# A change to a kernel

A Trainium2 kernel in Tile. Each change is traced through the code before it is run; then its result is given, and at the end why.

## The inputs

From the reference program:

~~~python
D_MODEL = 1024
BATCH = 1
SEQ = 512
DEPTH = 1
HEAD_DIM = 64
FOX_HEADS = 8
MOBA_HEADS = 8
FOX_WIDTH = FOX_HEADS * HEAD_DIM
MOBA_WIDTH = MOBA_HEADS * HEAD_DIM
ROPE_DIM = HEAD_DIM // 4
ROPE_THETA = 500000.0
FOX_Q_BLOCK = 128
FOX_FORGET_BIAS = 2.0
MOBA_BLOCK = 256
MOBA_TOPK = 3
MOBA_Q_CHUNK = 32
RMS_EPS = 1e-6
IN_SPLITS = (FOX_WIDTH, FOX_WIDTH, FOX_WIDTH, FOX_WIDTH,
             MOBA_WIDTH, MOBA_WIDTH, MOBA_WIDTH, MOBA_WIDTH,
             D_MODEL, D_MODEL, FOX_HEADS)
IN_WIDTH = 4 * FOX_WIDTH + 4 * MOBA_WIDTH + 2 * D_MODEL + FOX_HEADS
kernel_name = "fox_moba_gated_hybrid"
_drawn_inputs = setup_inputs
def setup_inputs(seed: int = 0) -> dict:
    key = jax.random.key(seed)
    ks = jax.random.split(key, 12)
    f32 = jnp.float32
    x = jax.random.normal(ks[0], (BATCH, SEQ, D_MODEL), f32)
    norm_g = 1.0 + 0.02 * jax.random.normal(ks[1], (DEPTH, D_MODEL), f32)
    w_in = jax.random.normal(ks[2], (DEPTH, D_MODEL, IN_WIDTH), f32) * D_MODEL ** -0.5
    b_f = FOX_FORGET_BIAS + 0.1 * jax.random.normal(ks[3], (DEPTH, FOX_HEADS), f32)
    b_gate = 0.02 * jax.random.normal(ks[4], (DEPTH, 2, D_MODEL), f32)
    fox_q_g = 1.0 + 0.02 * jax.random.normal(ks[5], (DEPTH, HEAD_DIM), f32)
    fox_k_g = 1.0 + 0.02 * jax.random.normal(ks[6], (DEPTH, HEAD_DIM), f32)
    moba_q_g = 1.0 + 0.02 * jax.random.normal(ks[7], (DEPTH, HEAD_DIM), f32)
    moba_k_g = 1.0 + 0.02 * jax.random.normal(ks[8], (DEPTH, HEAD_DIM), f32)
    w_fox = jax.random.normal(ks[9], (DEPTH, FOX_WIDTH, D_MODEL), f32) * FOX_WIDTH ** -0.5
    w_moba = jax.random.normal(ks[10], (DEPTH, MOBA_WIDTH, D_MODEL), f32) * MOBA_WIDTH ** -0.5
    w_out = jax.random.normal(ks[11], (DEPTH, D_MODEL, D_MODEL), f32) * D_MODEL ** -0.5
    return {"x": x, "norm_g": norm_g, "w_in": w_in, "b_f": b_f, "b_gate": b_gate,
            "fox_q_g": fox_q_g, "fox_k_g": fox_k_g, "moba_q_g": moba_q_g,
            "moba_k_g": moba_k_g, "w_fox": w_fox, "w_moba": w_moba, "w_out": w_out}
def setup_inputs(seed=0):
    import zlib
    import numpy as np
    out = dict(_drawn_inputs(seed))
    spreads = {}
    factors = {'norm_g': 8.0,
     'b_f': 6.431,
     'b_gate': 8.0,
     'fox_q_g': 8.0,
     'fox_k_g': 8.0,
     'moba_q_g': 8.0,
     'moba_k_g': 8.0}
    for name, (base, spread) in spreads.items():
        noise = np.random.default_rng([zlib.crc32(name.encode()), seed]).standard_normal(out[name].shape)
        drawn = base * np.exp(spread * noise) if base else spread * noise
        out[name] = __import__('jax').numpy.asarray(drawn.astype(out[name].dtype))
    for name, factor in factors.items():
        out[name] = (out[name] * factor).astype(out[name].dtype)
    return out
~~~

## The kernel

This version passes the check below. Parts that the changes do not touch are left out, as marked.

~~~python
from contextlib import ExitStack
import concourse.bass as bass
import concourse.tile as tile
from concourse import mybir
from concourse._compat import with_exitstack
F32 = mybir.dt.float32
F32R = mybir.dt.float32r
AF = mybir.ActivationFunctionType
OP = mybir.AluOpType
AX = mybir.AxisListType
P = 128
S = 512
D = 1024
NT = S // P
KT = D // P
HD = 64
CW = 256
EPS = 1e-6
NEG = -3.0e38
WARM = 9
WR = 4
C_NG, C_BG, C_FQ, C_FK, C_MQ, C_MK, C_BF, C_GQ, C_GK, C_END = 0, 8, 24, 25, 26, 27, 28, 36, 52, 68
@with_exitstack
def fox_moba_kernel(ctx: ExitStack, tc, xT, x, w_in, w_fl, w_fox, w_moba, w_out, cst, rope, out):
    nc = tc.nc
    V, A, G, T = nc.vector, nc.scalar, nc.gpsimd, nc.tensor
    con = ctx.enter_context(tc.tile_pool(name="con", bufs=1))
    sb = ctx.enter_context(tc.tile_pool(name="sb", bufs=1))
    dr = ctx.enter_context(tc.tile_pool(name="dr", bufs=1, space=bass.MemoryType.DRAM))
    ps = ctx.enter_context(tc.tile_pool(name="ps", bufs=1, space=bass.MemoryType.PSUM))
    stage = {}
    def enter(name):
        if stage:
            stage.pop("guard").__exit__(None, None, None)
        stage["guard"] = tc.tile_pool(name=name, bufs=1, reuse_waits="tile")
        stage["pool"] = stage["guard"].__enter__()
    def t2(tag, bufs, name, shape=(P, 512), dt=F32):
        pool = stage["pool"] if tag in ("qs", "pt", "pc", "ys") else sb
        return pool.tile(list(shape), dt, name=name, tag=tag, bufs=bufs)
    def pst(tag, bufs, name):
        return ps.tile([P, 512], F32, name=name, tag=tag, bufs=bufs)
# ... lines 42 to 45 left out
    XT, RAW = {}, {}
    def first_loads():
        def xt(eng, k):
            XT[k] = t2("y", 15, f"xt{k}")
            eng.dma_start(out=XT[k], in_=xT[:, k, :])
        def w(k0, k1):
            hf = k0 // 4
            if hf not in RAW:
                RAW[hf] = sb.tile([P, 4, CW], F32, name=f"wr_fqa{hf}", tag="wr", bufs=WR)
            nc.sync.dma_start(out=RAW[hf][:, k0 - 4 * hf:k1 - 4 * hf], in_=w_in[0, :, k0:k1, :])
# ... lines 56 to 73 left out
    warm = t2("u", 4, "warm", (P, P), dt=F32R)
    V.memset(warm.bitcast(F32), 0.0)
    wsc = t2("u", 4, "wsc", (P, 2))
# ... lines 77 to 81 left out
    G.memset(ones, 1.0)
    G.affine_select(ident, ones, pattern=[[1, P]], compare_op=OP.is_equal, fill=0.0,
                    base=0, channel_multiplier=-1)
    G.affine_select(triU, ones, pattern=[[1, P]], compare_op=OP.is_ge, fill=0.0,
                    base=0, channel_multiplier=-1)
    G.memset(mask, 0.0)
    G.affine_select(mask[:, 384:512], mask[:, 384:512], pattern=[[-1, P]], compare_op=OP.is_ge,
                    fill=NEG, base=0, channel_multiplier=1)
    def last_on(engine):
        return next(i for i in reversed(nc.cur_bb.bb.instructions) if i.engine == engine)
    def behind(engine=mybir.EngineType.DVE):
        return tc.issue_after(last_on(engine))
    Gh = con.tile([P, KT, S], F32R, name="Gh")
    Gl = con.tile([P, KT, S], F32R, name="Gl")
    Z = {}
    def split_x(*ks):
        for k in ks:
            Z[k] = [stage["pool"].tile([P, S], F32R, name=f"Z{hl}{k}") for hl in "hl"]
            for c in (slice(0, 256), slice(256, S)) if k == 0 else (slice(0, S),):
                xt = XT[k][:, c]
                zh, zl = (z[:, c] for z in Z[k])
                A.activation(zh, xt, AF.Copy, scale=col(C_NG + k))
# ... lines 104 to 115 stand in the diff
        nc.sync.dma_start(out=raw, in_=w_in[c0 // CW, :, 4 * hf:4 * hf + 4, :])
        hi, lo = split(raw, CW, f"{name}{hf}")
        f = wfl[:, 4 * hf:4 * hf + 4, :]
        A.activation(hi[:, :, CW:264], f, AF.Copy)
        V.tensor_tensor(out=lo[:, :, CW:264], in0=f, in1=hi[:, :, CW:264].bitcast(F32), op=OP.subtract)
        chunks.setdefault(name, []).append((hi, lo))
    def first_split(hf, between):
        raw = RAW[hf]
        hi = sb.tile([P, 4, 264], F32R, name=f"wh_fqa{hf}", tag="wh", bufs=4)
        lo = sb.tile([P, 4, 264], F32R, name=f"wl_fqa{hf}", tag="wl", bufs=4)
        for q, xs in enumerate(between):
            k = slice(2 * q, 2 * q + 2) if hf else slice(max(q, 2 * q - 2), max(q + 1, 2 * q))
            if hf == 0 and q < 2:
                with behind():
                    V.tensor_copy(hi[:, k, :CW], raw[:, k])
            else:
                A.activation(hi[:, k, :CW], raw[:, k], AF.Copy)
            with behind():
                V.tensor_tensor(out=lo[:, k, :CW], in0=raw[:, k], in1=hi[:, k, :CW].bitcast(F32), op=OP.subtract)
            split_x(*xs)
        chunks.setdefault("fqa", []).append((hi, lo))
    COLS = {}
    off = 0
    for nm in ("fq", "fk", "fv", "fz", "mq", "mk", "mv", "mz"):
        for hfn in ("a", "b"):
            COLS[nm + hfn] = off
            off += CW
    for nm in ("ga", "gb"):
# ... lines 144 to 156 stand in the diff
                preps[done["preps"]]()
# ... lines 158 to 163 stand in the diff
            group(name)
            return
        if name == "WO":
            group_o()
            return
        w, n, cnt = ((w_fox, int(name[2]), 1) if name[:2] == "wf" else (w_moba, int(name[2]), 1) if name[:2] == "wm"
# ... lines 170 to 180 stand in the diff
    mm = con.tile([P, NT], F32, name="mm")
    r = con.tile([P, NT], F32, name="r")
    e2 = con.tile([P, NT], F32, name="e2")
    mh = con.tile([P, 8], F32, name="mh")
    def x_stats():
        G.memset(mh, -0.5)
        for t in range(NT):
            for hf in range(2):
                xt = t2("u", 4, f"x{t}{hf}") if t == NT - 1 else t2("y", 15, f"x{t}{hf}")
                nc.sync.dma_start(out=xt, in_=x[t * P:(t + 1) * P, hf * 512:(hf + 1) * 512])
                A.activation(xt, xt, AF.Square, accum_out=ms2[:, t, hf:hf + 1])
        V.tensor_add(mm, ms2[:, :, 0], ms2[:, :, 1])
        V.tensor_scalar(mm, mm, 1.0 / D, EPS, op0=OP.mult, op1=OP.add)
        V.tensor_scalar(e2, mm, EPS, None, op0=OP.mult)
        G.tensor_tensor(out=r, in0=mm, in1=mh[:, :NT], op=OP.pow)
    rbc = con.tile([P, S], F32, name="rbc")
    def norm_row():
# ... lines 198 to 200 left out
        A.activation(rbc, p, AF.Copy)
    def normalise(*ks):
        for k in ks:
            V.scalar_tensor_tensor(XT[k], XT[k], col(C_NG + k), rbc, op0=OP.mult, op1=OP.mult)
            A.activation(Gh[:, k, :], XT[k], AF.Copy)
            V.tensor_tensor(out=Gl[:, k, :], in0=XT[k], in1=Gh[:, k, :].bitcast(F32), op=OP.subtract)
    HT = S // 2
    S_dram = [dr.tile([4, P, 4, HT], F32, name=f"s_dram{hl}") for hl in "hl"]
    S_AT = {"S3": 0, "S2": 1, "S1": 2, "S4": 3}
    SB = []
    def make_sums(k):
        def tl(tag, dt=F32):
            return t2("y", 15, f"sum_{tag}", dt=dt)
# ... lines 214 to 216 left out
        s3, s2, s1, s4 = f0[:, 0:HT], f0[:, HT:S], f1[:, 0:HT], f1[:, HT:S]
        for o, x, y, op in ((s3, a[:, 0:HT], a[:, HT:S], OP.subtract), (s1, a[:, HT:S], b[:, HT:S], OP.add),
                            (s2, s1, a[:, 0:HT], OP.subtract), (s4, b[:, 0:HT], s2, OP.subtract)):
            V.tensor_tensor(out=o, in0=x, in1=y, op=op)
        for i, f in enumerate((f0, f1)):
            hl = [tl("sh", F32R), tl("sl", F32R)]
            A.activation(hl[0], f, AF.Copy)
            V.tensor_tensor(out=hl[1], in0=f, in1=hl[0].bitcast(F32), op=OP.subtract)
            out.extend((d[2 * i:2 * i + 2, :, k, :].rearrange("s p t -> p s t"),
                        t.bitcast(F32).rearrange("p (s t) -> p s t", t=HT)) for d, t in zip(S_dram, hl))
# ... lines 227 to 230 left out
    def load_sums():
        for i in range(4):
            SB.append([stage["pool"].tile([P, 4, HT], F32R, name=f"S{i}{hl}") for hl in "hl"])
            for d, t in zip(S_dram, SB[i]):
                nc.gpsimd.dma_start(out=t.bitcast(F32), in_=d[i])
    def left(what, k):
        if what[0] == "S":
            return [x[:, k] for x in SB[S_AT[what]]]
        t, kk = int(what[1]) - 1, 4 * (int(what[2]) - 1) + k
        return [x[:, kk, t * HT:(t + 1) * HT] for x in (Gh, Gl)]
# ... lines 241 to 246 left out
    def unit_mm(p, name, t, hfs=(0, 1), first=True, last=True):
        n = 264 if name == "fka" else CW
        for hf in hfs:
            hi, lo = chunks[name][hf]
            for k in range(4):
                kk = 4 * hf + k
                st = slice(t * P, (t + 1) * P)
                T.matmul(p[:, :n], Gh[:, kk, st], hi[:, k, :n], start=(kk == 0), stop=False)
                T.matmul(p[:, :n], Gh[:, kk, st], lo[:, k, :n], start=False, stop=False)
                T.matmul(p[:, :n], Gl[:, kk, st], hi[:, k, :n], start=False, stop=(kk == KT - 1))
    def evac_qk(p, name, t):
        if name not in QN:
            QN[name] = sb.tile([P, NT, CW], F32, name=f"qn_{name}", tag="qk", bufs=4)
        A.activation(QN[name][:, t, :], p[:, :CW], AF.Copy)
        if name == "fka":
            V.scalar_tensor_tensor(xf[:, t, :], p[:, CW:264], r[:, t:t + 1], col(C_BF, 8),
                                   op0=OP.mult, op1=OP.add)
        if t % 2:
            norm_qk(name, slice(t - 1, t + 1))
            if name[0] == "m":
                do_rope(name, slice(t - 1, t + 1))
    def norm_qk(name, ts):
        qn = QN[name][:, ts, :]
        sq = t2("u", 4, "sq", (P, 2, CW))
        ss = sb.tile([P, 2, 4], F32, name="ss", tag="ss", bufs=4)
        ff = sb.tile([P, 2, 4], F32, name="ff", tag="ff", bufs=4)
        A.activation(sq, qn, AF.Square)
        V.tensor_reduce(out=ss, in_=sq.rearrange("p t (h d) -> p t h d", d=HD), axis=AX.X, op=OP.add)
        if name in ("fqa", "fka"):
            V.scalar_tensor_tensor(ss, ss, 1.0 / HD, e2[:, ts, None].to_broadcast([P, 2, 4]), op0=OP.mult, op1=OP.add)
        else:
            V.tensor_scalar(ss, ss, 1.0 / HD, EPS, op0=OP.mult, op1=OP.add)
        f2 = ff.rearrange("p t h -> p (t h)")
        G.tensor_tensor(out=f2, in0=ss.rearrange("p t h -> p (t h)"), in1=mh, op=OP.pow)
        q3 = qn.rearrange("p t (h d) -> p (t h) d", d=HD)
        G.tensor_tensor(out=q3, in0=q3, in1=f2[:, :, None].to_broadcast([P, 8, HD]), op=OP.mult)
    def evac_v(p, name, t):
        if name not in VT:
            VT[name] = sb.tile([P, NT, 4, P], F32R, name=f"v_{name}", tag="v", bufs=2)
        v = VT[name]
        pv = p[:, :CW].rearrange("p (h d) -> p h d", d=HD)
        A.activation(v[:, t, :, 0:HD], pv, AF.Copy)
        V.tensor_tensor(out=v[:, t, :, HD:P], in0=pv, in1=v[:, t, :, 0:HD].bitcast(F32), op=OP.subtract)
# ... lines 290 to 302 left out
    def do_rope(name, ts):
# ... lines 304 to 307 left out
        G.tensor_tensor(out=ra, in0=qn[:, :, :, 0:16],
                        in1=tab[:, ts, None, 0:16].to_broadcast([P, 2, 4, 16]), op=OP.mult)
        G.tensor_tensor(out=rb[:, :, :, 0:8], in0=qn[:, :, :, 8:16],
                        in1=tab[:, ts, None, 16:24].to_broadcast([P, 2, 4, 8]), op=OP.mult)
        G.tensor_tensor(out=rb[:, :, :, 8:16], in0=qn[:, :, :, 0:8],
                        in1=tab[:, ts, None, 24:32].to_broadcast([P, 2, 4, 8]), op=OP.mult)
        G.tensor_tensor(out=qn[:, :, :, 0:16], in0=ra, in1=rb, op=OP.add)
    def first_qk(name, tags):
        banks = [pst(tg, n, f"{name}_{i}") for i, (tg, n) in enumerate(tags)]
        n = 264 if name == "fka" else CW
        for kk in range(KT):
            hi, lo = chunks[name][kk // 4]
            k = kk % 4
            for t in range(NT):
                st = slice(t * P, (t + 1) * P)
                T.matmul(banks[t][:, :n], Z[kk][0][:, st], hi[:, k, :n], start=(kk == 0), stop=False)
                T.matmul(banks[t][:, :n], Z[kk][0][:, st], lo[:, k, :n], start=False, stop=False)
                T.matmul(banks[t][:, :n], Z[kk][1][:, st], hi[:, k, :n], start=False, stop=(kk == KT - 1))
# ... lines 326 to 335 left out
    def tr_mm(p, name, c):
        cc = slice(c * P, (c + 1) * P)
        for hf in range(2):
            hi, lo = chunks[name][hf]
            for k in range(4):
                kk = 4 * hf + k
                gh, gl = Z[kk] if name[0] == "f" else (Gh[:, kk, :], Gl[:, kk, :])
                T.matmul(p, hi[:, k, cc], gh, start=(kk == 0), stop=False)
                T.matmul(p, hi[:, k, cc], gl, start=False, stop=False)
                T.matmul(p, lo[:, k, cc], gh, start=False, stop=(kk == KT - 1))
    ZS = {}
    def unit_z(name, c):
        def go():
            p = (tp if name == "fzb" else pj)(f"pz_{name}{c}")
            tr_mm(p, name, c)
            z = t2("y", 15, f"zs_{name}{c}")
            s = t2("y", 15, "sg") if name == "mzb" else t2("u", 4, "sg")
            if name[0] == "f":
                V.tensor_tensor(out=z, in0=p, in1=rbc, op=OP.mult)
                A.activation(s, z, AF.Tanh, scale=0.5)
                V.scalar_tensor_tensor(z, s, 1.0, z, op0=OP.add, op1=OP.mult)
            else:
                A.activation(s, p, AF.Tanh, scale=0.5)
                V.scalar_tensor_tensor(z, s, 1.0, p, op0=OP.add, op1=OP.mult)
            ZS[name[0], 2 * (name[2] == "b") + c] = z
        return go
    LR = con.tile([64, S], F32R, name="LR")
    KLt, Q2t = {}, {}
    def zero_kl():
        for o in range(2):
            Q2t[o] = stage["pool"].tile([P, S], F32R, name=f"Q2{o}")
        for b in range(2):
            for o in range(2):
                KLt.setdefault(o, []).append(stage["pool"].tile([P, S], F32R, name=f"KL{o}{b}"))
        for o in range(2):
            rows = slice(HD, P) if o == 0 else slice(0, HD)
            for tl in KLt[o] + [Q2t[o]]:
                G.memset(tl[rows, :].bitcast(F32), 0.0)
    FG = []
    def forget_exp():
# ... lines 376 to 378 left out
        V.tensor_scalar(na, f2, -1.0, None, op0=OP.mult)
        V.tensor_tensor(out=na, in0=na, in1=f2, op=OP.min)
        A.activation(e, na, AF.Exp)
    def forget():
# ... lines 383 to 386 left out
        V.tensor_scalar(d, e, 2.0, None, op0=OP.add)
        V.reciprocal(d, d)
        V.tensor_tensor(out=s, in0=e, in1=d, op=OP.mult)
        V.tensor_tensor(out=s2, in0=s, in1=s, op=OP.mult)
        V.tensor_scalar(acc, s2, 1.0 / 17, None, op0=OP.mult)
        for k in (15, 13, 11, 9, 7, 5, 3):
            V.scalar_tensor_tensor(acc, acc, 1.0 / k, s2, op0=OP.add, op1=OP.mult)
        V.scalar_tensor_tensor(acc, acc, 1.0, s, op0=OP.add, op1=OP.mult)
        V.tensor_scalar(lf, f2, 0.0, None, op0=OP.min)
        V.scalar_tensor_tensor(lf, acc, -2.0, lf, op0=OP.mult, op1=OP.add)
        l3 = lf.rearrange("p (t h) -> p t h", h=8)
        V.memset(pre[:, 0, :], 0.0)
        for t in range(1, NT):
            V.tensor_tensor(out=pre[:, t, :], in0=pre[:, t - 1, :], in1=l3[:, t - 1, :], op=OP.add)
# ... lines 401 to 406 left out
        V.tensor_scalar(c8, pc[:, :n].rearrange("p (t h) -> p t h", h=8), 8.0, None, op0=OP.mult)
        V.tensor_copy(ch, c8)
        V.tensor_tensor(out=cl, in0=c8, in1=ch.bitcast(F32), op=OP.subtract)
        c4 = t2("u", 4, "c4", (P, NT, 64))
        V.memset(c4[:, :, 0:16], 1.0)
        V.memset(c4[:, :, 48:64], 1.0)
        V.tensor_copy(c4[:, :, 16:24], ch.bitcast(F32))
        V.tensor_copy(c4[:, :, 24:32], cl.bitcast(F32))
        V.tensor_scalar(c4[:, :, 32:40], ch.bitcast(F32), -1.0, None, op0=OP.mult)
        V.tensor_scalar(c4[:, :, 40:48], cl.bitcast(F32), -1.0, None, op0=OP.mult)
        pl = tp("p_LR")
        for t in range(NT):
            T.transpose(pl[:64, t * P:(t + 1) * P], c4[:, t, :], ident)
        A.activation(LR, pl[:64, :], AF.Copy)
    def moba_begin():
        for o in range(2):
# ... lines 423 to 435 stand in the diff
    R_dram = dr.tile([16, NT, P], F32, name="r_dram")
    def attn_group(br, half, gq, gk):
        fox = br == "f"
        qn, kn = QN[f"{br}q{half}"], QN[f"{br}k{half}"]
        hb = 4 * (half == "b") + (0 if fox else 8)
        last = br + half == "mb"
        direct = br + half != "fa"
        st = {}
        def Tr(pr):
            def go():
                pq, pk = tp("p_qT"), tp("p_kT")
                for t in range(NT):
                    T.transpose(pq[:, t * P:(t + 1) * P], qn[:, t, pr * P:(pr + 1) * P], ident)
                for t in range(NT):
                    T.transpose(pk[:, t * P:(t + 1) * P], kn[:, t, pr * P:(pr + 1) * P], ident)
                for o in range(2):
                    h = 2 * pr + o
                    me, ot = (slice(0, HD), slice(HD, P)) if o == 0 else (slice(HD, P), slice(0, HD))
                    qs = t2("qs", 4, "QS", dt=F32R)
                    kh = t2("qs", 4, "KH", dt=F32R)
                    kl = KLt[o][pr]
                    A.activation(qs[me, :], pq[me, :], AF.Copy, scale=gq[me, :])
                    V.scalar_tensor_tensor(qs[ot, :], pq[me, :], gq[me, :], qs[me, :].bitcast(F32),
                                           op0=OP.mult, op1=OP.subtract)
                    A.activation(kh[me, :], pk[me, :], AF.Copy, scale=gk[me, :])
                    if direct:
                        A.activation(kh[ot, :], pk[me, :], AF.Copy, scale=gk[me, :])
                    else:
                        nc.scalar.dma_start(out=kh[ot, :].bitcast(F32), in_=kh[me, :].bitcast(F32))
                    V.scalar_tensor_tensor(kl[me, :], pk[me, :], gk[me, :], kh[me, :].bitcast(F32),
                                           op0=OP.mult, op1=OP.subtract)
                    q2 = qs
                    if fox:
                        q2 = Q2t[o]
                        lr = slice(HD, HD + 4) if o == 0 else slice(0, 4)
# ... lines 471 to 473 left out
                        if direct:
# ... lines 475 to 477 left out
                    st[h] = (qs, kh, kl, q2)
            return go
        def Aa(h):
            def go():
                qs, kh, kl, q2 = st[h]
                hh = hb + h
                pts = []
                for i in range(NT):
                    n = P * (i + 1)
                    lg = pst("lg", 2, "lg")
                    qt = slice(i * P, (i + 1) * P)
                    T.matmul(lg[:, :n], qs[:, qt], kh[:, :n], start=True, stop=False)
                    T.matmul(lg[:, :n], q2[:, qt], kl[:, :n], start=False, stop=True)
                    pt = stage["pool"].tile([P, n], F32, name=f"p{i}", tag=f"p{i}", bufs=2)
                    V.tensor_tensor_reduce(pt, lg[:, :n], mask[:, 512 - n:512], -0.125, 3.0e38,
                                           op0=OP.add, op1=OP.min, accum_out=mkn[:, hh, i:i + 1])
                    A.activation(pt, pt, AF.Exp, bias=mkn[:, hh, i:i + 1], scale=-1.0,
                                 accum_out=rs[:, hh, i:i + 1])
                    pts.append(pt)
                st[h] = pts
# ... lines 498 to 505 left out
        def sums_out(pr):
# ... lines 507 to 509 left out
            rt = sb.tile([8, P], F32, name="rinv_t", tag="rinv_t", bufs=1)
            A.activation(rt, p[:8, :P], AF.Copy, scale=0.5)
            A.dma_start(out=R_dram[h0:h0 + 2].rearrange("h t p -> (h t) p"), in_=rt)
        def sums_in(pr):
            rb = st["r", pr] = (t2("u", 4, "rinv_bc") if last and pr else
                                stage["pool"].tile([P, S], F32, name="rinv_bc", tag="rinv_bc", bufs=1))
# ... lines 516 to 518 left out
        def Bb(h):
            def go():
                pts, vt = st[h], VT[f"{br}v{half}"]
# ... lines 522 to 525 left out
                def spl(p, n):
                    tag, w, bufs = ("pt", 512, 4) if n == 512 else ("pc", 256, 2)
                    hi = t2(tag, bufs, "pth", (P, w), F32R)
                    lo = t2(tag, bufs, "ptl", (P, w), F32R)
                    A.activation(hi[:, :n], p[:, :n], AF.Copy)
                    V.tensor_tensor(out=lo[:, :n], in0=p[:, :n], in1=hi[:, :n].bitcast(F32), op=OP.subtract)
                    return hi, lo
                def pvm(j, hl, c0, n, start, stop):
                    T.matmul(pv[:, P * j:P * j + n], vt[:, j, h, :], hl[0][:, c0:c0 + n], start=start, stop=False)
                    T.matmul(pv[:, P * j:P * j + n], vt[:, j, h, :], hl[1][:, c0:c0 + n], start=False, stop=stop)
# ... lines 536 to 553 left out
                if o == 0:
                    st["y", pr] = t2("u", 4, "ypair") if last and pr else t2("ys", 1, "ypair")
                y = st["y", pr]
                me, ot = (slice(0, HD), slice(HD, P)) if o == 0 else (slice(HD, P), slice(0, HD))
                sh = t2("u", 4, "ysh")
                A.activation(sh[me, :], pv[ot, :], AF.Copy)
                V.tensor_tensor(out=y[me, :], in0=pv[me, :], in1=sh[me, :], op=OP.add)
                if o == 0:
                    sums_out(pr)
                elif pr:
                    sums_in(1)
            return go
        def Yp(pr):
# ... lines 567 to 580 stand in the diff
    def br_mm(p, name, br, c):
        hi, lo = chunks[name][0]
        cc = slice(c * P, (c + 1) * P)
        for k in range(4):
            yh, yl = Y[br, k]
            T.matmul(p, hi[:, k, cc], yh, start=(k == 0), stop=False)
            T.matmul(p, hi[:, k, cc], yl, start=False, stop=False)
            T.matmul(p, lo[:, k, cc], yh, start=False, stop=(k == 3))
    def unit_f(i, c):
        def go():
            j = 2 * i + c
            p = pj(f"pf{j}")
            br_mm(p, f"wf{i}", "f", c)
            if j == 0:
                f = sb.tile([P, 4, S], F32, name="f03", tag="v", bufs=2)
                FS[0], FS[1] = f[:, 0:2, :], f[:, 2:4, :]
            elif j in (4, 6):
                FS[j // 2] = sb.tile([P, 2, S], F32, name=f"f{j}", tag="qk", bufs=4)
            A.activation(FS[i][:, c, :], p, AF.Copy)
        return go
    SG = {}
# ... lines 602 to 609 stand in the diff
        def sub(o, a, b):
            V.tensor_tensor(out=o, in0=a, in1=b, op=OP.subtract)
        def load(key, nm, hf):
            def go():
                R[key] = sb.tile([P, 4, CW], F32, name=f"wr_{nm}{hf}", tag="wr", bufs=WR)
                nc.sync.dma_start(out=R[key], in_=w_in[COLS[nm] // CW, :, 4 * hf:4 * hf + 4, :])
            return go
        def prep(n):
            def go():
                if n == 1:
                    sub(R["11"], R["12"], R["11"])
                    sub(R["12"], R["22"], R["12"])
                elif n == 3:
                    sub(R["12"], R["22"], R["11"])
                elif n == 5:
                    sub(R["21"], R["21"], R["12"])
                key = ("11", "12", "21", "12", "11", "21", "22")[n]
                B[n] = split(R[key], CW, f"{name}{n}")
            return go
        for key, nm, hf, last in (("11", wa, 0, 4), ("12", wb, 0, 5), ("22", wb, 1, 6), ("21", wa, 1, 5)):
            loads.append((load(key, nm, hf), base + last))
        preps.extend(prep(n) for n in range(7))
        def product(n):
            what, b = PRODUCTS[n]
            if n < 3:
                st[b] = pst(("pj", "tp", "tp")[b - 1], (2, 3, 3)[b - 1], f"pb{b}_{name}")
            p = st[b]
            hi, lo = B[n]
            for c in range(2):
                o = p[:, c * HT:(c + 1) * HT]
                cc = slice(c * P, (c + 1) * P)
                for k in range(4):
# ... lines 642 to 645 left out
                    T.matmul(o, lo[:, k, cc], lh, start=False, stop=(k == 3), skip_group_check=True)
        def two(a):
            return a.rearrange("p (c t) -> p c t", t=HT)
        def keep(n, b):
            st["e", n] = stage["pool"].tile([P, S], F32, name=f"e{n}_{name}", tag="e", bufs=3)
            A.activation(st["e", n], st[b], AF.Copy)
        def add(u, half, n, b):
            V.tensor_tensor(out=u[:, :, half * HT:(half + 1) * HT], in0=two(st[b]), in1=two(st["e", n]), op=OP.add)
        def evac(n):
            if n == 0:
                if ga or i == 0:
                    u = [sb.tile([P, 2, S], F32, name=f"u{name}{q}", tag="qk", bufs=4) for q in range(2)]
                else:
                    v4 = sb.tile([P, 4, S], F32, name=f"u{name}", tag="v", bufs=2)
                    u = [v4[:, 0:2, :], v4[:, 2:4, :]]
                st["u"] = u
                keep(1, 1)
            elif n == 1:
                keep(3, 3)
            elif n == 2:
                add(st["u"][0], 0, 1, 2)
            elif n == 3:
                keep(2, 1)
            elif n == 4:
                add(st["u"][1], 1, 3, 1)
            elif n == 5:
                add(st["u"][0], 1, 2, 3)
# ... lines 673 to 692 stand in the diff
                if q == 0:
                    A.activation(u[:, c, :], u[:, c, :], AF.Sigmoid, bias=col(bg + j0 + c))
                else:
                    A.activation(u[:, c, 0:HT], two(st[1])[:, c, :], AF.Sigmoid, bias=col(bg + j0 + c))
                    A.activation(u[:, c, HT:S], u[:, c, HT:S], AF.Sigmoid, bias=col(bg + j0 + c))
            if ga:
                f = FS[j0 // 2]
                V.tensor_tensor(out=f, in0=u, in1=f, op=OP.mult)
            else:
                SG[j0 // 2] = u
        def unit(n):
            def go():
# ... lines 705 to 713 left out
    def merge_a(i, c):
        if True:
# ... lines 716 to 719 left out
            V.tensor_tensor(out=u, in0=p, in1=u, op=OP.mult)
            V.tensor_tensor(out=u, in0=u, in1=FS[i][:, c, :], op=OP.add)
    def merge_b(i, c):
        if True:
            j = 2 * i + c
            u = SG[i][:, c, :]
            n = HT if j < 4 else S
            tiles = [stage["pool"].tile([P, S], F32R, name=f"mg{j}{q}", tag="mg", bufs=6) if i % 2
                     else t2("y", 15, f"mg{j}{q}", dt=F32R) for q in range(n // HT)]
            mh_, ml_ = (tiles[0][:, 0:HT], tiles[0][:, HT:S]) if j < 4 else tiles
            A.activation(mh_, u[:, 0:n], AF.Copy)
            V.tensor_tensor(out=ml_, in0=u[:, 0:n], in1=mh_.bitcast(F32), op=OP.subtract)
            MG[j] = (mh_, ml_)
    O_AT = {"S3": (0, HT), "S1": (0, 0), "S2": (4, 0), "S4": (4, HT)}
    def so(what, hl):
        k, c = O_AT[what]
        return (Gh, Gl)[hl][:, k:k + 4, c:c + HT]
    SF = {}
    def sum_o(m, what):
        a, b = SG[m], SG[m + 2]
        x, y, op = {"S1": (a[:, :, HT:S], b[:, :, HT:S], OP.add), "S2": (SF.get((m, "S1")), a[:, :, 0:HT], OP.subtract),
                    "S4": (b[:, :, 0:HT], SF.get((m, "S2")), OP.subtract),
                    "S3": (a[:, :, 0:HT], a[:, :, HT:S], OP.subtract)}[what]
        f = SF[m, what] = stage["pool"].tile([P, S], F32, name=f"so_{what}{m}", tag="sf", bufs=4).rearrange("p (k t) -> p k t", t=HT)
        V.tensor_tensor(out=f, in0=x, in1=y, op=op)
    def parts_o(m, what):
        f = SF[m, what]
        hi, lo = (so(what, q)[:, 2 * m:2 * m + 2, :] for q in range(2))
        A.activation(hi, f, AF.Copy)
        V.tensor_tensor(out=lo, in0=f, in1=hi.bitcast(F32), op=OP.subtract)
    O_PRODUCTS = (("A11", "11", 1), ("A12", "21", 2), ("S4", "22", 4), ("S3", "T3", 3), ("S2", "T2", 1),
                  ("S1", "T1", 1), ("A22", "T4", 3))
    def group_o():
        R, B, b, e = {}, {}, {}, {}
        base = len(preps)
        def src(key, c):
# ... lines 756 to 761 left out
        def load(key, c, pool=sb):
            tag, bufs = ("wr", WR) if pool is sb else ("wx", 4)
            R[key, c] = pool.tile([P, 4, CW], F32, name=f"wr_o{key}{c}", tag=tag, bufs=bufs)
            nc.sync.dma_start(out=dst(key, c), in_=src(key, c))
        def minus(key, c, plus):
            A.activation(R[key, c], R[key, c], AF.Copy, scale=-1.0)
            G.dma_start(out=dst(key, c), in_=src(plus, c), accum_op=OP.add)
        def sub(key, c, x, y):
            V.tensor_tensor(out=wide(R[key, c]), in0=wide(R[x, c]), in1=wide(R[y, c]), op=OP.subtract)
        def prep(n, c):
            def go():
                key = ("11", "21", "22", "12", "22", "11", "21")[n]
                if (n, c) == (2, 0):
                    hi, lo = (stage["pool"].tile([P, 4, CW], F32R, name=f"w{q}_o{n}{c}") for q in "hl")
                else:
                    hi, lo = (sb.tile([P, 4, 264], F32R, name=f"w{q}_o{n}{c}", tag=f"w{q}", bufs=4) for q in "hl")
                A.activation(wide(hi), wide(R[key, c]), AF.Copy)
                V.tensor_tensor(out=wide(lo), in0=wide(R[key, c]), in1=wide(hi).bitcast(F32), op=OP.subtract)
                B[n, c] = [wide(t).rearrange("p (n k c) -> p n k c", n=2, c=CW) for t in (hi, lo)]
                if n == 0:
                    minus("11", c, "12")
            return go
        for key in ("11", "21"):
            for c in range(2):
                loads.append((lambda key=key, c=c: load(key, c), base + 13))
        groups["prep"] = lambda n, cs=(0, 1): [prep(n, c)() for c in cs]
        def late_loads():
            for key in ("22", "12"):
                for c in range(2):
                    load(key, c, stage["pool"])
            for c in range(2):
                minus("12", c, "22")
        def left_o(what, k, t):
            if what[0] == "S":
                return [so(what, q)[:, k, t * P:(t + 1) * P] for q in range(2)]
            t0 = HT * (int(what[1]) - 1) + t * P
            return [z[:, t0:t0 + P] for z in MG[4 * (int(what[2]) - 1) + k]]
        def product(n):
            what, _, at = O_PRODUCTS[n]
# ... lines 801 to 805 left out
            for t, c in ((0, slice(0, 2)),) + (((1, slice(0, 1)), (1, slice(1, 2))) if at == 3 else ((1, slice(0, 2)),)):
                o = b[at][t + c.start].rearrange("p (n c) -> p n c", n=2)[:, 0:c.stop - c.start, :]
                for k in range(4):
                    hi, lo = B[n, k // 2]
# ... lines 810 to 812 left out
                    T.matmul(o, gh, lo[:, c, r, :], start=False, stop=False, skip_group_check=True)
                    T.matmul(o, gl, hi[:, c, r, :], start=False, stop=(k == 3), skip_group_check=True)
        def keep(at, tq, cq):
            e[at] = sb.tile([P, 2, S], F32, name=f"eo{at}", tag="qk", bufs=4)
            for t in range(2):
                if at == 3 and t:
                    for c in range(2):
                        A.activation(e[at][:, t, c * CW:(c + 1) * CW], b[at][t + c][:, :CW], AF.Copy)
                else:
                    A.activation(e[at][:, t, :], b[at][t], AF.Copy)
                t0 = tq * HT + t * P
                G.dma_start(out=e[at][:, t, :], in_=x[t0:t0 + P, cq * 512:(cq + 1) * 512], accum_op=OP.add)
        def result(bb, ee, tq, cq, parts=1):
            for t in range(2):
                o = t2("u", 4, "ot")
                t0 = tq * HT + t * P
                n = 512 // (parts if t else 1)
                for c in range(0, 512, n):
                    V.tensor_tensor(out=o[:, c:c + n], in0=b[bb][t + 1][:, :n] if c else b[bb][t][:, :n], in1=e[ee][:, t, c:c + n], op=OP.add)
                    eng = nc.scalar if c == 0 else nc.sync
                    eng.dma_start(out=out[t0:t0 + P, cq * 512 + c:cq * 512 + c + n], in_=o[:, c:c + n])
# ... lines 834 to 837 left out
                result(2, 1, 0, 0)
            elif n == 2:
                keep(4, 0, 1)
            elif n == 3:
                keep(3, 1, 1)
            elif n == 4:
                b[6] = b[1]
                keep(6, 1, 0)
            elif n == 5:
                pass
            else:
                result(3, 6, 1, 0, 2)
        groups["out"] = result
# ... lines 851 to 858 stand in the diff
    def units(name):
        k = name[:2]
        if k[0] == "G":
            return groups[name]
        if k == "wf":
            return [unit_f(int(name[2]), c) for c in range(2)]
        if k == "wm":
            i = int(name[2])
            return [unit_m(i, c) if i % 2 == 0 else (lambda c=c: merge_a(i, c)) for c in range(2)]
        if k[1] == "z":
            return [unit_z(name, c) for c in range(2)]
        return [unit(name, t) for t in range(4)]
    def filler(names):
        res = []
        for nm in names:
            for n, u in enumerate(units(nm)):
                def go(i=first_prep[nm] + (n if nm[0] == "G" else 0), u=u):
                    pump(i)
                    u()
                res.append(go)
        return res
# ... lines 880 to 889 left out
    def seq(names):
        for u in filler(names):
# ... lines 892 to 895 left out
    load_fl("fka", COLS["fka"], 0)
    load_fl("fka", COLS["fka"], 1)
    b1 = first_qk("fqa", (("pj", 2), ("pj", 2), ("lg", 2), ("lg", 2)))
    x_stats()
    for t in range(NT):
        evac_qk(b1[t], "fqa", t)
    norm_row()
    b2 = first_qk("fka", (("tp", 3), ("tp", 3), ("tp", 3), ("pv", 1)))
    for t in range(NT):
        evac_qk(b2[t], "fka", t)
    forget_exp()
    pump(0)
    fz = filler(["fza", "fzb"])
    for k, u in enumerate(fz):
        u()
        if k < 3:
            normalise(*range(3 * k, min(3 * k + 3, 8)))
    forget()
    seq(["fva"])
    enter("attention")
# ... lines 916 to 924 stand in the diff
        nxt = []
        def following(n=n, nxt=nxt):
            br, half, cq, ck = plan[n + 1][:4]
            if n == 1:
                moba_begin()
            nxt.extend(attn_group(br, half, col(cq), col(ck)))
            nxt[0][0]()
        fill = filler(plan[n][4])
        if n == 0:
            for k in range(4):
                store = []
                at = 3 * k
                def with_sums(u=fill[at], k=k, store=store):
                    u()
                    with tc.issue_after(last_on(mybir.EngineType.DVE)):
                        store.append(make_sums(k))
                def with_store(u=fill[at + 1], store=store):
                    u()
                    store[0]()
                fill[at], fill[at + 1] = with_sums, with_store
        inter(body + ([following] if n < 3 else []) + tail, fill)
        if n < 3:
            at = 2
            body, tail = nxt[1][:at] + gate + nxt[1][at:], nxt[2]
            gate = nxt[3]
# ... lines 950 to 956 stand in the diff
            gate[0]()
    seq(["wm0", "wm2", "GB1"])
    enter("end")
    groups["WO"]()
    prep, product, evac, sub, result = (groups[k] for k in ("prep", "product", "evac", "sub", "out"))
    m1, m3 = filler(["wm1"]), filler(["wm3"])
    if True:
        m1[0]()
        prep(0)
        m1[1]()
        for what in ("S1", "S2", "S4", "S3"):
            sum_o(0, what)
# ... lines 969 to 973 left out
        prep(1)
        prep(2, (0,))
# ... lines 976 to 985 left out
        with behind():
            prep(2, (1,))
# ... lines 988 to 991 left out
        prep(3)
# ... lines 993 to 998 left out
        prep(4)
        product(3)
        evac(3)
        with behind():
            parts_o(1, "S1")
            prep(5)
# ... lines 1005 to 1008 left out
        prep(6)
# ... lines 1010 to 1015 left out
def _layout(inputs):
# ... lines 1017 to 1019 left out
    x = a["x"].reshape(S, D)
# ... lines 1021 to 1024 left out
    cst[:, C_FQ] = np.tile(a["fox_q_g"].reshape(HD), 2)
    cst[:, C_FK] = np.tile(a["fox_k_g"].reshape(HD), 2)
    for c, cg, nm in ((C_MQ, C_GQ, "moba_q_g"), (C_MK, C_GK, "moba_k_g")):
# ... lines 1028 to 1032 left out
    ang = (np.arange(S, dtype=f)[:, None] * inv[None, :]).astype(f)
# ... lines 1034 to 1036 left out
    def pack(w):
        k, n = w.shape[0] // P, w.shape[1] // CW
        return w.reshape(k, P, n, CW).transpose(2, 1, 0, 3)
    d = {
        "xT": x.T.reshape(KT, P, S).transpose(1, 0, 2), "x": x, "w_in": pack(w_in[:, :6144]),
# ... lines 1042 to 1046 left out
_OUTS = [((S, D), "float32")]
def kernel(**inputs):
# ... lines 1049 to 1055 left out
    for name, a in _layout(inputs).items():
        arrays[f"in_{name}_dram"] = a
        args.append(nc.dram_tensor(f"in_{name}_dram", a.shape, _mybir.dt.from_np(a.dtype), kind="ExternalInput").ap())
    for i, (shape, dtype) in enumerate(_OUTS):
        dt = _mybir.dt.from_np(_np.dtype(dtype))
        args.append(nc.dram_tensor(f"out_{i}_dram", shape, dt, kind="ExternalOutput").ap())
# ... lines 1062 to 1064 left out
    return r.results[0]["out_0_dram"].reshape(1, S, D)
~~~

## The check

Each version is built for the chip and then run in the instruction-level simulator with its race detector on. The run must end, and the outputs must be finite and agree with the reference within bounds. A version can fail by a data race, a semaphore race, a deadlock, NaN or inf, wrong values, a read of memory that it has not written, or a refusal by the build. The simulator fills memory that was never written with NaN and refuses most reads of bytes that still belong to an earlier tile. Tile gives a tile its slot at its first write; tiles of one tag take their slots in the order in which the code first writes them, while other ready work may be reordered; a deadlock over slots is found when the kernel is built.

## Change 1, to the kernel above

~~~diff
--- before.py
+++ after.py
@@ -104,12 +104,11 @@
                 with behind():
                     V.scalar_tensor_tensor(zl, xt, col(C_NG + k), zh.bitcast(F32), op0=OP.mult, op1=OP.subtract)
     chunks = {}
-    def split(src, n, name, half=False):
+    def split(src, n, name):
         hi = sb.tile([P, 4, 264], F32R, name=f"wh_{name}", tag="wh", bufs=4)
         lo = sb.tile([P, 4, 264], F32R, name=f"wl_{name}", tag="wl", bufs=4)
         A.activation(hi[:, :, 0:n], src, AF.Copy)
-        for eng, q in ((V, slice(0, 2)), (G, slice(2, 4))) if half else ((V, slice(0, 4)),):
-            eng.tensor_tensor(out=lo[:, q, 0:n], in0=src[:, q], in1=hi[:, q, 0:n].bitcast(F32), op=OP.subtract)
+        V.tensor_tensor(out=lo[:, :, 0:n], in0=src, in1=hi[:, :, 0:n].bitcast(F32), op=OP.subtract)
         return hi, lo
     def load_fl(name, c0, hf):
         raw = sb.tile([P, 4, CW], F32, name=f"wr_{name}{hf}", tag="qk", bufs=4)
@@ -144,13 +143,13 @@
         for i in range(4):
             COLS[f"{nm}{i}"] = off
             off += CW
-    HALF = [False]
     loads, preps, first_prep = [], [], {}
+    direct = {}
     done = {"loads": 0, "preps": 0}
     def pump(i):
         while True:
             j = done["loads"]
-            if j < len(loads) and (j < WR or loads[j - WR][1] < done["preps"]):
+            if j < len(loads) and (loads[j][1] <= i + 5 if j in direct else j < WR or loads[j - WR][1] < done["preps"]):
                 loads[j][0]()
                 done["loads"] += 1
             elif done["preps"] < len(preps) and done["preps"] <= i + 3:
@@ -158,6 +157,26 @@
                 done["preps"] += 1
             else:
                 return
+    def by_transfer(name, hf, src):
+        pair = []
+        third = len(direct) % 3 == 2 and name[:2] != "wf"
+        def rows(t):
+            return t.rearrange("p a b -> p (a b)")[:, 0:1024]
+        def tile_(hl):
+            if third:
+                return rows(sb.tile([P, 4, CW], F32R, name=f"w{hl}_{name}{hf}", tag="wr", bufs=WR))
+            return rows(sb.tile([P, 4, 264], F32R, name=f"w{hl}_{name}{hf}", tag=f"w{hl}", bufs=4))
+        def load():
+            pair.append(tile_("h"))
+            G.dma_start(out=pair[0], in_=src.rearrange("p k c -> p (k c)"))
+        def prep():
+            pair.append(tile_("l"))
+            A.activation(pair[1], pair[0].bitcast(F32), AF.Copy, scale=-1.0)
+            G.dma_start(out=pair[1], in_=src.rearrange("p k c -> p (k c)"), accum_op=OP.add)
+            chunks.setdefault(name, []).append([t.rearrange("p (k c) -> p k c", c=CW) for t in pair])
+        direct[len(loads)] = name
+        loads.append((load, len(preps)))
+        preps.append(prep)
     def stream(name):
         first_prep[name] = len(preps)
         if name[0] == "G":
@@ -170,11 +189,14 @@
                      else (w_in, COLS[name] // CW, 2))
         for hf in range(cnt):
             raw = {}
+            if name[0] == "m" or name[:2] == "wf" or name in ("fqb", "fkb", "fvb"):
+                by_transfer(name, hf, w[n, :, 4 * hf:4 * hf + 4, :])
+                continue
             def load(hf=hf, raw=raw):
                 raw[0] = sb.tile([P, 4, CW], F32, name=f"wr_{name}{hf}", tag="wr", bufs=WR)
                 nc.sync.dma_start(out=raw[0], in_=w[n, :, 4 * hf:4 * hf + 4, :])
             def prep(hf=hf, raw=raw):
-                chunks.setdefault(name, []).append(split(raw[0], CW, f"{name}{hf}", HALF[0] and name[1] in "qkvz"))
+                chunks.setdefault(name, []).append(split(raw[0], CW, f"{name}{hf}"))
             loads.append((load, len(preps)))
             preps.append(prep)
     ms2 = con.tile([P, NT, 2], F32, name="ms2")
@@ -423,13 +445,7 @@
             rows = slice(HD, HD + 32) if o == 0 else slice(0, 32)
             for tl in KLt[o]:
                 G.memset(tl[rows, :].bitcast(F32), 0.0)
-    Y, YM = {}, {}
-    def y_parts(br, gp, y):
-        yh = t2("y", 15, f"yh{br}{gp}", dt=F32R)
-        yl = t2("y", 15, f"yl{br}{gp}", dt=F32R)
-        A.activation(yh, y, AF.Copy)
-        V.tensor_tensor(out=yl, in0=y, in1=yh.bitcast(F32), op=OP.subtract)
-        Y[br, gp] = (yh, yl)
+    Y = {}
     mkn = con.tile([P, 16, 4], F32, name="negm")
     rs = con.tile([P, 16, 4], F32, name="rsum")
     ri = con.tile([P, 16, 4], F32, name="rinv")
@@ -567,14 +583,14 @@
             def go():
                 y = st["y", pr]
                 gp = 2 * (half == "b") + pr
+                yh = t2("y", 15, f"yh{br}{gp}", dt=F32R)
+                yl = t2("y", 15, f"yl{br}{gp}", dt=F32R)
                 zr = st["r", pr]
-                if not fox:
-                    ym = YM[gp] = t2("y", 15, f"ym{gp}")
-                    V.tensor_tensor(out=ym, in0=y, in1=zr, op=OP.mult)
-                    return
                 G.tensor_tensor(out=zr, in0=ZS[br, gp], in1=zr, op=OP.mult)
                 V.tensor_tensor(out=y, in0=y, in1=zr, op=OP.mult)
-                y_parts(br, gp, y)
+                A.activation(yh, y, AF.Copy)
+                V.tensor_tensor(out=yl, in0=y, in1=yh.bitcast(F32), op=OP.subtract)
+                Y[br, gp] = (yh, yl)
             return go
         return ([Tr(0)], [Aa(0), Aa(1), Tr(1), Bb(0), Aa(2), Bb(1), Yp(0), Aa(3)], [Bb(2), Bb(3)], [Yp(1)])
     FS, MG = {}, {}
@@ -602,8 +618,8 @@
     PRODUCTS = (("A11", 1), ("S3", 3), ("A12", 2), ("S2", 1), ("S1", 1), ("A22", 3), ("S4", 1))
     groups = {}
     def group(name):
-        ga, gz, i = name[1] == "A", name[1] == "Z", int(name[2])
-        wa, wb = ("mza", "mzb") if gz else (f"g{'a' if ga else 'b'}{i}", f"g{'a' if ga else 'b'}{i + 2}")
+        ga, i = name[1] == "A", int(name[2])
+        wa, wb = (f"g{'a' if ga else 'b'}{i}", f"g{'a' if ga else 'b'}{i + 2}")
         st = {}
         R, B = {}, {}
         base = len(preps)
@@ -673,20 +689,7 @@
                 finish(0)
             else:
                 finish(1)
-        def finish_z(q):
-            u = st["u"][q]
-            for c in range(2):
-                s = t2("u", 4, "sg")
-                for h in ((slice(0, S),) if q == 0 else (slice(0, HT), slice(HT, S))):
-                    z = two(st[1])[:, c, :] if q and h.start == 0 else u[:, c, h]
-                    A.activation(s[:, h], z, AF.Tanh, scale=0.5)
-                    V.scalar_tensor_tensor(u[:, c, h], s[:, h], 1.0, z, op0=OP.add, op1=OP.mult)
-                ym = YM[2 * q + c]
-                G.tensor_tensor(out=ym, in0=u[:, c, :], in1=ym, op=OP.mult)
-                y_parts("m", 2 * q + c, ym)
         def finish(q):
-            if gz:
-                return finish_z(q)
             u, j0 = st["u"][q], 2 * i + 4 * q
             bg = C_BG + (0 if ga else 8)
             for c in range(2):
@@ -851,8 +854,8 @@
         groups["product"], groups["evac"] = product, evac
         groups["sub"] = lambda *key: [sub(key[0], c, *key[1:]) for c in range(2)]
         groups["WO"] = late_loads
-    order = ["fqa", "fka", "fza", "fzb", "fva", "fqb", "fkb", "fvb", "mqa", "mka", "mva", "mqb", "mkb", "mvb", "wf0", "wf1", "wf2", "wf3",
-             "GZ0", "GA0", "GA1", "GB0", "wm0", "wm2",
+    order = ["fqa", "fka", "fza", "fzb", "fva", "fqb", "fkb", "fvb", "mqa", "mka", "mva", "mza", "mqb", "mkb", "mvb", "mzb", "wf0", "wf1", "wf2", "wf3",
+             "GA0", "GA1", "GB0", "wm0", "wm2",
              "GB1", "wm1", "wm3", "WO"]
     for nm in order[2:]:
         stream(nm)
@@ -916,9 +919,9 @@
     zero_kl()
     rope_tables()
     plan = (("f", "a", C_FQ, C_FK, ["fqb", "fkb", "fvb", "mqa"]),
-            ("f", "b", C_FQ, C_FK, ["mka", "mva", "mqb"]),
-            ("m", "a", C_MQ, C_MK, ["mkb", "mvb"]),
-            ("m", "b", C_MQ, C_MK, ["wf0", "wf1", "wf2"]))
+            ("f", "b", C_FQ, C_FK, ["mka", "mva", "mza"]),
+            ("m", "a", C_MQ, C_MK, ["mqb", "mkb", "mvb"]),
+            ("m", "b", C_MQ, C_MK, ["mzb", "wf0", "wf1", "wf2"]))
     head, body, tail, gate = attn_group("f", "a", col(C_FQ), col(C_FK))
     head[0]()
     for n in range(4):
@@ -950,7 +953,7 @@
     seq(["wf3"])
     enter("gates")
     load_sums()
-    fill = filler(["GZ0", "GA0", "GA1", "GB0"])
+    fill = filler(["GA0", "GA1", "GB0"])
     for n, u in enumerate(fill):
         u()
         if n == 2:
~~~

### Trace

1. Hunks in order.
- `split` loses `half`; the low part is now one VectorE subtract (tags wh, wl).
- `HALF` goes, `direct = {}` arrives, and `pump` gets a separate load rule for direct entries.
- `by_transfer` is new: high and low F32R tiles in wh/wl, or both in wr for every third entry, with two GpSimd DMAs and one ScalarE copy.
- `stream` sends the "m" names, "wf", fqb, fkb and fvb there.
- `y_parts` and `YM` go; `Yp` treats both branches alike (tag y).
- `group` loses the Z form; `order`, `plan` and the gates filler put mza and mzb back as `unit_z` units.

2. `split`. `src` is [128,4,256], and so is `hi[:, :, 0:n]`. The remaining callers pass three arguments or fewer. No use of `HALF` survives in the printed lines.

3. Shapes in `by_transfer`. A [P,4,264] tile flattens to 1056 and is cut to 1024; a [P,4,256] tile gives exactly 1024. The source `w[n, :, 4*hf:4*hf+4, :]` is packed (n, P, k, CW), so "p k c -> p (k c)" is one run of 1024 floats. The result is viewed as [P,4,256]. Do readers go past column 256? Only fka uses `n = 264`, and it is not direct. `tr_mm` and `br_mm` stop at 256.

4. Is the first DMA legal, fp32 DRAM into F32R without a bitcast? The Trainium skill's DMA page says a float32r destination always casts and that a casting DMA belongs to GpSimd; the line is `G.dma_start(out=pair[0], ...)`. The high part therefore arrives as F32R.

5. Low part: `A.activation(pair[1], pair[0].bitcast(F32), AF.Copy, scale=-1.0)` writes -hi, exact since hi already has F32R precision. Then `accum_op=OP.add` adds src, giving src - hi, the same as the old subtraction up to F32R rounding. Accumulation is also GpSimd-only, so the engine is right. The skill does not say whether cast and accumulate combine in one DMA; that remains a small risk. The same page warns about accumulates beside other accesses of the same bytes: the copy precedes and the matmuls follow on the same tile, and Tile tracks both dependencies. No destination element is named twice.

6. Slots in steady state. Direct entry d has prep index d+6 (fza 0-1, fzb 2-3, fva 4-5, fqb 6-7, and so on). At `pump(i)` loads reach i+5 and preps i+3. Thirds are d = 2, 5, 8, ..., that is preps 8, 11, 14, 17, 20, 23, 26. Six live entries hold two thirds, so wh needs 4 of 4. wl needs at most 3. wr needs two highs and two lows, 4 of 4. Example `pump(8)`: wh has 9, 10, 12, 13; wr has h8, l8, h11, l11. It fits.

7. First transition. `pump(2)` puts loads before preps: h6 and h7 take the slots of fza, then preps 4 and 5 need those of fzb, whose units come later in the code. Is that a cycle? The fzb matmuls need `Z`, preps 2 and 3, and two of three tp banks; none needs prep 4. Their completion frees the slots. At `pump(4)`, h9 waits for one of 4 to 7; the fva units need pj, ScalarE and VectorE, and preps 6 and 7 need h6 and h7, written earlier. No cycle.

8. Last transition. wf1 (d = 23) is excluded from the thirds by `name[:2] != "wf"`. `pump(26)` then holds 27, 28, 29, 30, 31 in wh, five against four slots. So h31 waits for the mzb units. Those use h26, l26, h27, l27, a pj bank, y tiles, ScalarE and VectorE, and nothing that GpSimd queues behind h31. Negations 28 and 29 depend on h28 and h29, which are earlier. This costs a stall only.

9. wr against GA0. At `pump(26)`, j=32 needs `loads[28][1]=28 < done`, then j=33 needs 29 < 30: R11 and R12 join h26 and l26, four. At `pump(28)`, R22 and R21 follow once mzb has released 26. Then `pump(29)` does prep 32: wh holds wf1, wf2, wf3 and 32, four. By `pump(32)` it is 32 to 35.

10. Tag y, 15 slots. Phase 4: eight fox Y tiles, four for MoBA gp 0 and 1, and two mzb gates make 14. `Yp(0)` of mb writes yh as the 15th; the gate of gp 2 is read by the GpSimd multiply before that, freeing a slot for yl. gp 3 needs two more; its `Yp(1)` is the remaining gate, and the printed `gate[0]()` follows. The exact line between `seq(["wf3"])` and the gates units is partly left out, though the gate closure is called before wm0 reads it. In mzb: 8 fox, 2 for gp 0, 1 older gate (gp 1), 2 new and one `sg`, 14 of 15.

11. Does phase 3 write QN mqb and mkb before `following` reads them? The fill is mqb, mkb, mvb, 12 units, with 8 needed. `following` is tenth of twelve items; an even spread has run about nine. `inter` is left out, so this is likely but not shown. For n=1 only mka's 4 of 10 are needed.

12. qk and v tags: mqb and mkb move later, after fqb and fkb are read by `Tr(1)`; mvb follows fvb's last use. `f03` takes mva's slot after phase 3. Dropping GZ0 lessens pressure on qk.

13. MoBA value: z(1+tanh(z/2)) with rinv scaled by 0.5, the same as the fox path. `Y["m", gp]` is written in `Yp`, under the name `br_mm` reads. The local `direct` in `attn_group` shadows the dictionary only there.

14. Weighing: nothing certain breaks. The riskiest access is the accumulate into lo, closed by the GpSimd queue and the tile dependency on the ScalarE negation. Slot use is tight but acyclic. The version should pass; a build refusal of cast with accumulate, or a slot deadlock, is the residual risk.

Verdict before the run: it passes the check (chance of passing: 72 in 100).

### Result

The version passed the check. It also gave the right result on a Trainium2 chip.

## Why change 1 passed

A near version deadlocked:

~~~text
DeadlockException: Deadlock detected!
Tile wl_wm30_4685 (needed by I-4686, InstActivation from kernel.py::174) is waiting for a slot of tag 'wr' of pool 'sb' (bufs=4); all of that tag's slots are held by wh_wm30_4619, wr_o110_4625, wr_o111_4627, wr_o210_4658.
If the tiles on a line above must be live at the same time, raise bufs= for their tag or give some of them another tag.
  line 1065, in kernel: with _tile.TileContext(nc, schedule_with_timeline_sim=True) as tc:
~~~

From that version to this one:

~~~diff
--- before.py
+++ after.py
@@ -190,5 +190,5 @@
         for hf in range(cnt):
             raw = {}
-            if name[0] in "mw" or name[2:] == "b" and name != "fzb":
+            if name[0] == "m" or name[:2] == "wf" or name in ("fqb", "fkb", "fvb"):
                 by_transfer(name, hf, w[n, :, 4 * hf:4 * hf + 4, :])
                 continue
~~~

The place where the near version broke is tag `wr`, `bufs=4`, where direct and ordinary loads meet. For ordinary loads, `loads[j - WR][1] < done["preps"]` assumes one `wr` slot per load. Every third direct entry, unless it has a `wf` name, takes two: high at its load, low at its prep.

The line that keeps the tail right is `if name[0] == "m" or name[:2] == "wf" or name in ("fqb", "fkb", "fvb"):`, which leaves wm1 and wm3 ordinary. Their raw tile is one slot, and `split` writes only `wh` and `wl`.

The near version's `name[0] in "mw"` made wm3 direct entry 29, and 29 % 3 == 2. Its low tile belongs to prep 63. The four WO loads wait on preps 61, 60, 62 and 63, so three come before prep 63. With `wh_wm30` they are the four holders in the message: `wr_o110`, `wr_o111`, `wr_o210`. `wl_wm30` has no slot; `wh_wm30` stays held until the ScalarE negation that needs that slot and the matmuls have finished, and the WO tiles until later code that depends on wm3.

At GA0 the same mix holds: h26 and l26 are written before R11 and R12, and mzb's units, before `pump(28)`, release them. The rule comes from the code and the message.

The trace in hindsight. The forecast was right. Step 9 closed the real `wr` risk at GA0, and its numbers recount correctly. No step tested the wm3 to WO boundary, where the near version broke; there the passing version needs no `wr` slot at prep 63.

Step 8 omits that `pump(24)` already asks for five `wh` tiles (24, 25, 27, 28 and 29), so h29 waits for the mvb units in the same way.

Step 10 is false in saying the line "is partly left out": the last hunk prints `if n == 2:` and `gate[0]()` follows it. It also omits why gp 3 fits: `seq(["wf3"])` comes earlier and is the last reader of the eight fox tiles.

Step 11 rested on the unseen `inter`. Step 5's doubt about cast with accumulate is settled by the pass and the chip run, as is step 14's residual slot deadlock. Step 14 ranked the accumulate riskiest, while the near run points to `wr` slots. It is also wrong to credit the GpSimd queue with closing that access: the two GpSimd DMAs write different tiles, and the accumulate is held behind the ScalarE negation by the tile dependency alone.

To carry over. When a change makes some entries of a prefetch stream take two slots of a shared tag, recount that tag at each boundary with entries whose load rule assumes one slot each, and check that the second tile is written before later loads fill the tag.
